# A change to a kernel

A Trainium2 kernel in raw Bass. Each change is traced through the code before it is run; then its result is given, and at the end why.

## The inputs

From the reference program:

~~~python
D_MODEL = 2048
BATCH = 1
SEQ = 512
DEPTH = 1
MEM_LEN = 256
MIX_W = D_MODEL
LRU_W = MIX_W // 4
LRU_BLOCKS = 4
LRU_CONV = 4
LRU_C = 8.0
ML_W = 3 * MIX_W // 8
ML_HEADS = 4
ML_DH = ML_W // ML_HEADS
ML_QKV_BLOCK = 4
ML_CONV = 4
ML_CHUNK = 128
MO_W = MIX_W - LRU_W - ML_W
MO_HEADS = 6
MO_DH = MO_W // MO_HEADS
MOBA_BLOCK = 256
MOBA_TOPK = 3
MOBA_Q_CHUNK = 16
XA_HEADS = 4
XA_DH = 128
XA_W = XA_HEADS * XA_DH
RMS_EPS = 1e-6
LN_EPS = 1e-5
NEG_INF = -1e30
SPLIT_SIZES = (LRU_W, LRU_W, ML_W, ML_W, ML_W, ML_HEADS, ML_HEADS, MO_W, MO_W, MO_W, MO_W)
IN_COLS = sum(SPLIT_SIZES)
SPLIT_POINTS = tuple(int(v) for v in np.cumsum(SPLIT_SIZES)[:-1])
N_MEM = 256
EPS = 1e-6
NEG = -1e30
POOL_WINDOWS = (2, 4, 8, 16)
POOL_GROUPS = 4
POOL_GW = D_MODEL // 8
POOL_W = POOL_GROUPS * POOL_GW
SWA_CONFIGS = ((128, 1), (512, 4), (2048, 16))
SWA_GROUPS = 3
SWA_HPG = 4
SWA_HEADS = SWA_GROUPS * SWA_HPG
HEAD_DIM = 128
SWA_QKV = SWA_HEADS * HEAD_DIM
BLK = 128
GLA_HEADS = 4
def setup_inputs(seed=0):
    out = dict(first_inputs(seed))
    for name, value in second_inputs(seed + 1).items():
        if name != "x":
            out[name + "_2"] = value
    return out
def setup_inputs(seed=0):
    import zlib
    import numpy as np
    out = dict(_drawn_inputs(seed))
    spreads = {}
    factors = {'lru_ba': 8.0,
     'lru_bx': 8.0,
     'ml_conv_b': 3.846,
     'ml_bi': 8.0,
     'ml_norm_g': 5.972,
     'xa_norm_g': 8.0,
     'mem_norm_g': 8.0,
     'g_mem_2': 8.0,
     'pool_scale_2': 21.849,
     'w_alpha_2': 4.757,
     'b_alpha_2': 8.0,
     'g_gla_2': 8.0,
     'w_br_swa_2': 3.183}
    for name, (base, spread) in spreads.items():
        noise = np.random.default_rng([zlib.crc32(name.encode()), seed]).standard_normal(out[name].shape)
        drawn = base * np.exp(spread * noise) if base else spread * noise
        out[name] = jnp.asarray(drawn.astype(out[name].dtype))
    for name, factor in factors.items():
        out[name] = (out[name] * factor).astype(out[name].dtype)
    return out
~~~

## The kernel

This version passes the check below. Parts that the changes do not touch are left out, as marked.

~~~python
from contextlib import ExitStack
import concourse.bass as bass
from concourse import mybir
ALU = mybir.AluOpType
ACT = mybir.ActivationFunctionType
AX = mybir.AxisListType.X
F32 = mybir.dt.float32
F32R = mybir.dt.float32r
U32 = mybir.dt.uint32
P = 128
T = 512
NT = T // P
D = 2048
KT = D // P
M = 256
# ... lines 16 to 28 left out
MO_HEADS, XA_HEADS, SWA_GROUPS, SWA_HPG, MEM_HEADS = 6, 4, 3, 4, 4
# ... lines 30 to 36 left out
M_REGION = 44480
# ... lines 38 to 47 left out
PARAM = {}
# ... lines 49 to 59 left out
NPARAM = _c
CAUSAL = [(0, t + 1) for t in range(NT)]
WINDOW = [(max(t - 1, 0), min(t + 1, 2)) for t in range(NT)]
FULL = [(0, 2)] * NT
SWA_COLS = (0, 896, 1408, 1920)
# ... lines 65 to 71 stand in the diff
        assert len(set(self.names)) == len(self.names)
    def value(self, name, task=0):
        return task * len(self.names) + self.names.index(name) + 1
class Chain:
    def __init__(self, eng, sem):
        self.eng, self.sem, self.base, self.n = eng, sem, 0, 0
# ... lines 78 to 81 left out
    def inc(self, ins):
        ins.then_inc(self.sem, 1)
        self.n += 1
    def enter(self, i, per):
        self.before = self.base + self.n
# ... lines 87 to 90 left out
def build(nc, a, out, stop=None):
    with ExitStack() as ctx:
        base = (nc.sbuf_base + 63) // 64 * 64
        place = [base]
        def take(size):
            at = place[0]
            place[0] += (size + 63) // 64 * 64
            return at
        def at(name, shape, offset, dt=F32):
            return nc.alloc_sbuf_tensor_at(name, shape, dt, offset=offset)
# ... lines 101 to 105 left out
        class Region:
            def __init__(self, *stretches):
                self.stretches = [list(s) for s in stretches]
            def __call__(self, name, shape, dt=F32):
                n = 4
                for d in shape[1:]:
                    n *= d
                n = (n + 63) // 64 * 64
                for s in self.stretches:
                    if s[0] + n <= s[1]:
                        s[0] += n
                        return at(name, shape, s[0] - n, dt)
                raise ValueError(f"no room for {name}: {n} in {self.stretches}")
# ... lines 119 to 123 left out
        m_at = take(M_REGION)
        m_end = m_at + M_REGION
# ... lines 126 to 129 left out
        k1, v1 = at("k1", [P, 4, M], kv1_at), at("v1", [P, 4, 2, P], kv1_at + 4096)
# ... lines 131 to 148 left out
        S = [psum(f"s{i}") for i in range(4)]
        TB = [psum("t0"), psum("t1")]
        def sem(name):
            return ctx.enter_context(nc.semaphore(name))
# ... lines 153 to 157 left out
        ht_ready, yh_ready = sem("ht_ready"), sem("yh_ready")
# ... lines 159 to 169 left out
        def wait(eng, ev, name, task=0):
# ... lines 171 to 186 left out
        l_xc, l_tr, l_ti, l_t, l_rd, l_q, l_a, l_s, l_h, l_tz, l_sz = [
            lru(f"l_{n}", [P, T]) for n in "xc tr ti t rd q a s h tz sz".split()]
        ml = Region((m_at, m_at + 27648), (m_at + 32768, m_end))
        mb = Region((m_at + 27648, m_at + 32768))
# ... lines 191 to 193 left out
        m_e = [at("m_e0", [P, 1280], xy_at + 10 * 2048), ml("m_e1", [P, 1280])]
# ... lines 195 to 198 left out
        m_wd, m_bdmask = at("m_wd", [P, 3, 6, 4], xy_at + 7 * 2048), at("m_bdmask", [P, P], xy_at + 8 * 2048)
        mr = Region((xy_at + 10 * 2048, xy_at + 16 * 2048))
        r_ig, r_f, r_b, r_r = [mr(f"r_{n}", [P, T]) for n in "ig f b r".split()]
        m_g, m_gc = mr("m_g", [P, T]), mr("m_gc", [P, NT, P])
        m_vc = m_uc
        mo = Region((m_at, m_end))
        a_v, a_q, a_k, a_vt, a_z = [mo(f"a_{n}", [P, T]) for n in "v q k vt z".split()]
        a_l, a_pt = mo("a_l", [P, 1280]), mo("a_pt", [P, 1280])
        a_st = mo("a_st", [P, 12])
        a_strip = mo("a_strip", [P, T])
# ... lines 209 to 220 stand in the diff
        x3u = at("x3u", [P, NT, T], lr_at + 4096 + 64)
        n_diag = at("n_diag", [P, NT, P], o_at)
        g_vt = at("g_vt", [P, NT, GLA_HEADS * GLA_DV], xy_at)
        gl = Region((kv1_at, kv1_at + 8192), (m_at + 32768, m_end), (xy_at + 16384, xy_at + 32768))
        g_kkt, g_at, g_mask = [gl(f"g_{n}", [P, NT, P]) for n in "kkt at mask".split()]
# ... lines 226 to 229 left out
        g_o = at("g_o", [P, NT, GLA_DV], gl.stretches[2][0])
        g_kt, g_kk, g_x, g_b, g_e, g_y, g_qt = [gl(f"g_{n}", [P, T]) for n in "kt kk x b e y qt".split()]
# ... lines 232 to 234 left out
        mg = Region((m_at + 32768, m_end))
        e_th, e_tmp = [mg("e_th0", [P, T]), mg("e_th1", [P, T])], mg("e_tmp", [P, T])
        yh = at("yh", [P, 8, T], m_at, F32R)
        yl = at("yl", [P, 8, T], m_at + 16384, F32R)
        y_f = at("y_f", [P, 8, T], m_at + 16384)
        sw = Region((m_at + 8192, m_at + 16384), (m_at + 24576, m_end), (kv1_at, kv1_at + 8192))
# ... lines 241 to 257 left out
        mm = Region((m_at + 32768, m_end), (kv1_at, kv1_at + 8192))
        c_q, c_z0, c_z1 = [mm(f"c_{n}", [P, T]) for n in "q z0 z1".split()]
        c_z = [c_z0, c_z1]
        c_st = mm("c_st", [P, 12])
        c_l = at("c_l", [P, 1024], kv1_at)
        c_pt = at("c_pt", [P, 1024], kv1_at + 4096)
        x3t = at("x3t", [P, NT, D], m_at)
        g_row = at("g_row", [P, D], m_at + 32768)
        y_tok = at("y_tok", [P, NT, D], xy_at)
# ... lines 267 to 269 left out
        x_r = small[:, 38:42]
        HT_X, HT_Y, HT_X1, HT_U, HT_H2, HT_MERGED = range(0, 6 * KT, KT)
        Z_X1 = 1
        YH_XA, YH_GLA, YH_SWA, YH_MEM, YH_POOL, YH_END = 0, 4, 12, 16, 20, 28
        A_MO, A_XA, A_MEM = 0, 6, 10
        def ready(n):
            return not isinstance(n, int) or n > 0
        def classes(t):
            return t.rearrange("p (i c b) -> p b c i", c=4, b=4)
        def need(eng, s, n):
            if ready(n):
# ... lines 281 to 288 stand in the diff
        par_pe, par_dve = sem("par_pe"), sem("par_dve")
        mem_t = [sem("mem_t0"), sem("mem_t1")]
        mem_hi, mem_ready = sem("mem_hi"), [sem("mem_ready0"), sem("mem_ready1")]
        in_ss, in_root, in_rec, in_diag, r_rows, r_mem_kept = [sem(f"in_{n}") for n in "ss root rec diag rows mem_kept".split()]
# ... lines 293 to 296 left out
        mlg_in, mlg_hi, mlg_ready, mlg_done = [sem(f"mlg_{n}") for n in "in hi ready done".split()]
        mlg_pe, mlg_act, mlg_dve = events("mlg_pe", "gates g"), events("mlg_act", "ln rows gc"), \
            events("mlg_dve", "rows")
        ml_pe = events("ml_pe", "qk0 v0 qk1 v1 qk2 la0 lb0 v2 o0 la1 o1 sa0 sb0 sc0 lb1 num0 o2 sa1 sb1 sc1 num1 "
                       "y0 y1 y2")
        ml_act = events("ml_act", "th0 q0 th1 vt0 q1 th2 vt1 q2 o0 f0 d0 vt2 o1 f1 d1 o2 z0 z1 root z2")
        ml_dve = events("ml_dve", "uc0 k0 v0 uc1 k1 v1 uc2 k2 v2 ot0 ot1 ea0 eb0 ec0 h0 ot2 ea1 eb1 ec1 h1 hn y")
        gla_pe = events("gla_pe", "kk at kv o ot")
        gla_wh, gla_zp, gla_ln, gla_bc, gla_ex = [sem(f"gla_{n}") for n in "wh zp ln bc ex".split()]
        gla_act = events("gla_act", "z0 z1 sq root hi0 hi1")
        gla_kkt_done, gla_qt = sem("gla_kkt_done"), sem("gla_qt")
        gla_dve = events("gla_dve", "kt kk at st o")
        gla_yd = events("gla_yd", "y0 y1")
        lr_in, lr_hi, lr_ready, glr_done, glr_kept = [sem(n) for n in "lr_in lr_hi lr_ready glr_done glr_kept".split()]
        gv_done, gv_act, gv_dve = sem("gv_done"), sem("gv_act"), sem("gv_dve")
        gf_in, x2_t, x2_sq, x2_sq3 = [sem(n) for n in "gf_in x2_t x2_sq x2_sq3".split()]
        x3_kept, x3_out, x2_ms, x2_root = [sem(n) for n in "x3_kept x3_out x2_ms x2_root".split()]
        h2_diag, r_pe, r_kept = [sem(n) for n in "h2_diag r_pe r_kept".split()]
# ... lines 315 to 323 left out
        yh_f, yh_hi = [sem(n) for n in "yh_f yh_hi".split()]
# ... lines 325 to 360 left out
            def unit(b, j, w, c):
                half(b, j, w[0:1024, bass.ds(c, P)])
                half(b, j + 1, w[1024:2048, bass.ds(c, P)])
# ... lines 364 to 536 left out
        def _(pe):
# ... lines 538 to 553 left out
            def unit(b, j, qb, q, cols=(0, T), fresh=None, among=None, behind={}):
                bank_wait(qb, q)
                dst = proj[q % 2][:, 0:cols[1] - cols[0]]
                f = None if fresh is None else (ht_ready, fresh)
                then = dict(behind) if among is None else {**behind, 8: among}
                ends = sorted({*then, 8, 16})
                for k0, k1 in zip([0] + ends, ends):
                    accumulate(b, j + k0 // 8, dst, range(k0, k1), k0 % 8, ht_hi, ht_lo, cols, k0 == 0, k1 == 16, f,
                               part=k1 % 8 > 0)
                    if k1 in then:
                        then[k1]()
            def taken(qb, q):
                pe.wait_ge(bank_free[q % 2], qb + q // 2 + 1)
            def transposes(dst, srcs):
                for n, src in enumerate(srcs):
                    k, m = src.shape
                    ins = pe.transpose(dst[0:m, n * P:n * P + k], src, ident[0:k, 0:k])
                return ins
            def blocks(tile, n=NT):
                return [tile[:, t * P:(t + 1) * P] for t in range(n)]
# ... lines 574 to 675 left out
            for pr in range(ML_PAIRS):
# ... lines 677 to 680 left out
                order = [0]
# ... lines 682 to 769 left out
                if pr == 0:
                    wait(pe, mlg_act, "rows")
                    transposes(TB[1], blocks(m_g)).then_inc(mlg_pe.sem, 1)
# ... lines 773 to 787 left out
            def scores(n, q, k, geo, k0=None, all_taken=None):
                pe.wait_ge(att_ok, n + 1)
                for t, (b0, nb) in enumerate(geo):
# ... lines 791 to 794 left out
                    pe.matmul(S[t][:, 0:nb * P], q[:, t * P:(t + 1) * P], k[:, b0 * P:(b0 + nb) * P],
                              start=True, stop=True).then_inc(att_s, 1)
            def probs_t(n, l, geo, ts):
                offs = [sum(g[1] for g in geo[:t]) * P for t in range(NT)]
                for t in ts:
                    pe.wait_ge(att_w, n * 4 + t + 1)
                    transposes(TB[t % 2], [l[:, offs[t] + x * P:offs[t] + (x + 1) * P] for x in range(geo[t][1])]
                               ).then_inc(att_p, 1)
            def values(n, l, pt, v, geo, begun=False):
                offs = [sum(g[1] for g in geo[:t]) * P for t in range(NT)]
                def product(t):
                    b0, nb = geo[t]
                    pe.wait_ge(att_c, n * 4 + t + 1)
                    for x in range(nb):
                        ins = pe.matmul(S[0][:, t * P:(t + 1) * P], v(b0 + x), pt[:, offs[t] + x * P:offs[t] + (x + 1) * P],
                                        start=x == 0, stop=x == nb - 1)
                    return ins
                if not begun:
                    probs_t(n, l, geo, range(2))
                for t in range(2):
                    product(t)
                    probs_t(n, l, geo, (t + 2,))
# ... lines 817 to 825 stand in the diff
            def tok(t):
                return lambda b: t[:, b * P:(b + 1) * P]
            def moba_head(b, qb, i, last=False):
                unit(b, 0, qb, 0)
                unit(b, 2, qb, 1)
                taken(qb, 0)
                v_t((att_y, i + 1), a_v)
# ... lines 833 to 836 left out
                def moba_probs():
                    pe.wait_ge(att_vc, i + 1)
                    probs_t(i, a_l, CAUSAL, range(2))
                unit(b, 6, qb, 3, behind={1: moba_scores} if last else {1: moba_scores, 14: moba_probs})
                if not last:
                    moba_values(i, True)
            def moba_values(i, begun=False):
                pe.wait_ge(att_vc, i + 1)
# ... lines 845 to 864 left out
            def token_sums(count, acc, dst):
                pe.wait_ge(norm_acc, count)
                for t in range(NT):
                    ins = pe.matmul(dst[:, 4 * t:4 * t + 4], acc[:, t * P:(t + 1) * P], ones[:, 0:4], start=True, stop=True)
# ... lines 869 to 898 stand in the diff
                        bank_wait(Q2["xwo"], q)
                    accumulate(wb, 0, proj[q][:], [kt], q + 2 * kt, o_hi, o_lo, (0, T), kt == 0, kt == 3,
                               (yh_ready, YH_XA), part=kt < 3, done=q == 1)
            unit(b, 0, qb, 0, fresh=HT_X1)
            token_sums(Z_X1 + KT, n_acc, TB[1])
# ... lines 904 to 927 stand in the diff
                pe.wait_ge(bank_free[1], Q2["xwo"] + 2 * g + 2)
                for t in range(NT):
                    if g:
                        pe.wait_ge(x3_kept, 4 * g - 3 + t)
                    transposes(S[t], [xy[:, 4 * g + n, t * P:(t + 1) * P] for n in range(4)]).then_inc(x2_t, 1)
            for n in range(2, KT):
                bank_wait(Q2["xwo"], n)
                accumulate(H4["xwo"], n // 2, proj[n % 2][:], range(4), n % 2, o_hi, o_lo, (0, T), True, True,
# ... lines 936 to 938 left out
            def v_rows(blk, t, kts):
                for kt in kts:
                    pe.wait_ge(lo_done, th(H4["gv"], kt))
                    pe.wait_ge(ht_ready, HT_U + kt + 1)
                    wh, wl = [w[:, kt % RING, blk * T:blk * T + T] for w in (w_hi, w_lo)]
                    for m, (x, w) in enumerate(((ht_hi, wh), (ht_lo, wh), (ht_hi, wl))):
                        ins = pe.matmul(VB[blk][t][:], x[:, kt, t * P:(t + 1) * P], w, start=kt == 0 and m == 0,
                                        stop=kt == KT - 1 and m == 2)
                    if blk == 1 and t == NT - 1:
# ... lines 948 to 985 left out
            def gla_o(i):
                wait(pe, gla_dve, "st", i)
# ... lines 988 to 1005 left out
            def gla_scores(i):
                wait(pe, gla_dve, "kk", i)
                transposes(TB[0], blocks(g_kk)).then_inc(gla_pe.sem, 1)
# ... lines 1009 to 1020 left out
            def low_rank():
                pe.wait_ge(lr_ready, 1)
                pe.wait_ge(gv_act, 2)
                narrow(TB[1][:], lr_w, 32, HT_H2).then_inc(glr_done, 1)
# ... lines 1025 to 1049 left out
            def merge(name, yh0, behind=None):
# ... lines 1051 to 1054 left out
                def four(i, begun=True, last=False):
                    b, qb = i * 3 + b0, i * 4 + q0
                    for t in range(4):
                        if t < 3 or not last:
                            unit(b, 2 + 3 * t, qb, 2 * t + 2)
                        if not t and not begun:
                            pe.wait_ge(yh_ready, yh0 + 8)
# ... lines 1062 to 1070 left out
            def swa_scores(qb, i, g):
# ... lines 1072 to 1074 left out
                else:
                    pe.wait_ge(yh_f, i + XA_HEADS)
# ... lines 1077 to 1097 left out
            def swa_probs(i, x):
# ... lines 1099 to 1102 left out
                transposes(TB[x % 2], [w_l[:, c:c + P] for c in range(c0, c1, P)]).then_inc(swa_pe.sem, 1)
            def swa_values(i, x):
                g = max(x - 1, 0)
                pe.wait_ge(att_vc, i * 3 + MO_HEADS + g + 1)
# ... lines 1107 to 1154 left out
            def merge_sm_four(i, first):
                b, qb = i * 5 + H4["merge_sm"], i * 8 + Q2["merge_sm"]
                for t in range(4):
# ... lines 1158 to 1161 left out
                    if first and t == 0:
                        pe.wait_ge(yh_ready, YH_MEM + 3)
                    for x in range(2):
                        bank_wait(qb, 4 * t + 2 + x)
                        if first and t == 0 and x:
                            pe.wait_ge(yh_ready, YH_MEM + 4)
# ... lines 1168 to 1215 left out
        def _(act):
# ... lines 1217 to 1232 left out
            def phase_end():
                phase[0] += 1
                act.wait_ge(act_chain, link.base + link.n)
                act.sem_inc(act_phase, 1)
# ... lines 1237 to 1246 left out
            def in_square(n):
# ... lines 1248 to 1256 left out
                act.activation(unread[:], src, ACT.Square, accum_out=r_in[:, n:n + 1]).then_inc(in_ss, 1)
# ... lines 1258 to 1263 left out
            for kt in range(KT):
# ... lines 1265 to 1272 left out
                if kt == 11:
                    act.wait_ge(in_ss, 8)
                    act.activation(r_in, r_in, ACT.Sqrt, scale=1.0 / D, bias=eps_rms).then_inc(in_root, 1)
# ... lines 1276 to 1308 left out
            act.activation(lru_half_c, lru_half_c, ACT.Ln, bias=ones[:, 0:1]).then_inc(lru_lam, 1)
# ... lines 1310 to 1327 left out
            def lru_gate(i):
                wait(act, lru_pe, "gates", i)
                link(act.activation(l_tr[:], S[0][:], ACT.Tanh, scale=0.5, bias=lru_hba[:, bass.ds(i, 1)]))
                act.activation(l_ti[:], S[1][:], ACT.Tanh, scale=0.5, bias=lru_hbx[:, bass.ds(i, 1)]).then_inc(lru_act.sem, 1)
                c = lru_half_c[:, bass.ds(i, 1)]
                act.activation(l_t[:], l_tr[:], ACT.Tanh, scale=c, bias=c).then_inc(lru_act.sem, 1)
# ... lines 1334 to 1353 left out
            for pr in range(ML_PAIRS):
                order = [0]
# ... lines 1356 to 1393 left out
                def ml_oz(x):
# ... lines 1395 to 1400 left out
                    act.sem_inc(free, 1)
# ... lines 1402 to 1404 left out
                def ml_far(hh):
                    wait(act, mlg_act, "gc")
                    wait(act, ml_pe, f"la{hh}", pr)
                    for kt in range(NT - 1):
                        ins = act.activation(m_ew(hh, kt, kt + 1, NT - 1 - kt), S[3][:, (kt + 1) * P:T], ACT.Exp,
                                             bias=m_gc[:, kt, 2 * pr + hh:2 * pr + hh + 1])
# ... lines 1411 to 1413 left out
                def ml_near(hh):
                    wait(act, ml_pe, f"lb{hh}", pr)
                    for kt in range(NT):
                        ins = act.activation(m_ew(hh, kt, kt), S[3][:, kt * P:(kt + 1) * P], ACT.Exp,
                                             bias=m_gc[:, kt, 2 * pr + hh:2 * pr + hh + 1])
# ... lines 1419 to 1423 left out
                if pr == 0:
# ... lines 1425 to 1429 left out
                    act.activation(r_b[0:4, :], r_b[0:4, :], ACT.Ln, bias=ones[0:4, 0:1]).then_inc(mlg_act.sem, 1)
# ... lines 1431 to 1439 left out
                if pr == 0:
                    wait(act, mlg_dve, "rows")
                    act.activation(m_g[64:68, :], r_ig[0:4, :], ACT.Exp).then_inc(mlg_act.sem, 1)
                ml_th(2)
                ml_ahead(4)
                if pr == 0:
                    wait(act, mlg_pe, "g")
                    act.activation(m_gc[:], TB[1][:].rearrange("p (c n) -> p c n", n=P), ACT.Copy).then_inc(mlg_act.sem, 1)
# ... lines 1448 to 1470 left out
            def exps(n, st, l, geo, masked):
                offs = [sum(g[1] for g in geo[:t]) * P for t in range(NT)]
                for t, (b0, nb) in enumerate(geo):
                    act.wait_ge(att_l, n * 4 + t + 1)
                    lt = l[:, offs[t]:offs[t] + nb * P]
                    act.activation(lt, lt if masked else S[t][:, 0:nb * P], ACT.Exp, bias=st[:, t:t + 1],
                                   accum_out=st[:, 4 + t:5 + t]).then_inc(att_e, 1)
            def weighted(n, st, l, geo):
                offs = [sum(g[1] for g in geo[:t]) * P for t in range(NT)]
                act.wait_ge(att_rc, n + 1)
                for t in range(NT):
                    lt = l[:, offs[t]:offs[t] + geo[t][1] * P]
                    act.activation(lt, lt, ACT.Copy, scale=st[:, 8 + t:9 + t]).then_inc(att_w, 1)
            def copies(n, pt, geo, ts=range(NT)):
                offs = [sum(g[1] for g in geo[:t]) * P for t in range(NT)]
                for t in ts:
                    nb = geo[t][1]
                    act.wait_ge(att_p, n * 4 + t + 1)
                    act.activation(pt[:, offs[t]:offs[t] + nb * P], TB[t % 2][:, 0:nb * P], ACT.Copy).then_inc(att_c, 1)
# ... lines 1490 to 1492 left out
            def moba_head(b, i, begun, last=False):
# ... lines 1494 to 1500 left out
                act.wait_ge(att_vt, i + 1)
                act.wait_ge(att_ok, i + 1)
                act.activation(a_vt[:], TB[0][:], ACT.Copy).then_inc(att_vc, 1)
# ... lines 1504 to 1515 left out
                act.wait_ge(att_y, i + 1)
# ... lines 1517 to 1524 left out
            act.wait_ge(att_y, MO_HEADS)
# ... lines 1526 to 1528 left out
            act.wait_ge(att_y, MO_HEADS + 1)
# ... lines 1530 to 1556 left out
            squares(xy[:, KT - 1, :], n_sq[:], Z_X1 + KT - 1)
            x1_highs(range(12, KT))
            ahead(H4["xq"], 1, 1)
            nt = {"rstd": n_rstd, "t": [n_t0, n_t1]}
            def xa_query(h):
# ... lines 1562 to 1580 stand in the diff
            act.activation(x_r, TB[1][:, 0:16].rearrange("p (t c) -> p t c", c=4)[:, :, 0], ACT.Sqrt, scale=1.0 / D,
                           bias=eps_rms).then_inc(norm_root, 1)
            act.dma_start(gf_row[:], a["final_norm_g"].rearrange("(o d) -> o d", o=1).to_broadcast([P, D])).then_inc(gf_in, 16)
# ... lines 1584 to 1602 stand in the diff
                act.wait_ge(x2_t, 4 * g + t + 1)
                need(act, x2_sq, 4 * g + t)
                act.activation(n_t0[:], S[t][:], ACT.Square, accum_out=n_ss[:, 4 * t + g:4 * t + g + 1]).then_inc(x2_sq, 1)
            def x3_square(g, t):
                act.wait_ge(x3_kept, 4 * g + t + 1)
                need(act, x2_sq3, 4 * g + t)
                k = 16 + 4 * t + g
                act.activation(n_t1[:], x3u[:, t, :], ACT.Square, accum_out=n_ss[:, k:k + 1]).then_inc(x2_sq3, 1)
# ... lines 1611 to 1613 left out
            for n in range(KT + 1):
                if n % 2 == 0 and n < KT:
                    ahead(H4["xwo"], n // 2, 1)
                elif n == KT - 1:
                    ahead(H4["gv"], 0, 1)
                elif n == KT:
# ... lines 1620 to 1648 left out
            def v_kept(blk):
                for t in range(2):
                    act.wait_ge(gv_done, 4 * blk + t + 1)
# ... lines 1652 to 1661 left out
            def merge(name, branch, parts=("first", "rest")):
                b0, q0 = H4[name], Q2[name]
                def gate(b, j, q, n, t):
                    unit_in(b, j + 1)
                    need(act, bank_free[1], q)
                    act.activation(e_th[t % 2][:], proj[0][:], ACT.Tanh, scale=0.5,
                                   bias=par[:, bass.ds(n + PARAM["b_merge"] + branch * KT, 1)]
# ... lines 1669 to 1689 left out
            def gla_root(i):
# ... lines 1691 to 1698 left out
                act.activation(g_rs, g_sq, ACT.Sqrt, scale=1.0 / GLA_DV, bias=eps_rms).then_inc(gla_act.sem, 1)
            def gla_kkt(i):
                wait(act, gla_pe, "kk", i)
                act.activation(g_kkt[:], TB[0][:].rearrange("p (c n) -> p c n", n=P), ACT.Copy).then_inc(gla_kkt_done, 1)
            def gla_logs(i):
# ... lines 1704 to 1709 left out
                act.activation(g_e[:], g_e[:], ACT.Ln, bias=ones[:, 0:1]).then_inc(gla_ln, 1)
# ... lines 1711 to 1753 left out
            def swa_high(i):
                act.wait_ge(yh_f, i + XA_HEADS + 1)
                act.activation(yh[:, bass.ds(i, 1), :], w_z[:].rearrange("p (a n) -> p a n", a=1), ACT.Copy
                               ).then_inc(yh_hi, 1)
# ... lines 1758 to 1785 left out
            def swa_copy(i, x):
                wait(act, swa_pe, f"p{x}", i)
                c0, c1 = SWA_SETS[x]
                act.activation(w_pt[:, x % 2, 0:c1 - c0], TB[x % 2][:, 0:c1 - c0], ACT.Copy).then_inc(swa_act.sem, 1)
# ... lines 1790 to 1793 left out
            def swa_head(b, i, before):
                for g in range(SWA_GROUPS + 1):
# ... lines 1796 to 1812 left out
                    act.wait_ge(att_vt, i * 3 + MO_HEADS + g + 1)
                    act.activation(w_vt[:, g, :], TB[0][:], ACT.Copy).then_inc(att_vc, 1)
# ... lines 1815 to 1817 left out
                act.activation(w_wt, w_wt, ACT.Exp).then_inc(swa_act.sem, 1)
                unit_in(b, 19)
                act.wait_ge(yh_ready, i + YH_SWA)
# ... lines 1821 to 1830 left out
            def mem_high(i):
                act.wait_ge(yh_f, i + 9)
                act.activation(yh[:, i + 4, :], c_z[i % 2][:], ACT.Copy).then_inc(yh_hi, 1)
            for i in range(MEM_HEADS):
# ... lines 1835 to 1841 left out
                act.wait_ge(att_s, (i + A_MEM) * 4)
# ... lines 1843 to 1847 left out
                if i > 1:
                    act.wait_ge(yh_ready, i - 1 + YH_MEM)
# ... lines 1850 to 1852 left out
            def merge_sm_gate(b, qb, i, t, x):
                unit_in(b, 5 * t + 1 + 2 * x)
                need(act, bank_free[x], qb + 2 * t)
                act.activation(e_th[x][:], proj[x][:], ACT.Tanh, scale=0.5,
                               bias=par[:, bass.ds(i * 4 + PARAM["b_merge"] + (1, 3)[x] * KT + t, 1)]
# ... lines 1858 to 1867 left out
            act.wait_ge(yh_ready, YH_MEM + n)
# ... lines 1869 to 1883 left out
            for g in range(POOL_GROUPS):
                for u in range(4):
# ... lines 1886 to 1891 left out
                    else:
                        x = u - 2
                        if g or x:
                            act.wait_ge(yh_ready, YH_POOL + 2 * g + x)
# ... lines 1896 to 1943 left out
        def _(dve):
            link = Chain(dve, dve_chain)
            MUL, ADD, SUB, MAX, MIN = ALU.mult, ALU.add, ALU.subtract, ALU.max, ALU.min
# ... lines 1947 to 2105 left out
            for pr in range(ML_PAIRS):
                order = [0]
# ... lines 2108 to 2217 left out
                dve.sem_inc(ml_var, 1)
# ... lines 2219 to 2241 left out
            def logits(n, st, l, geo, strip=None, slope=None, s0=0):
                offs = [sum(g[1] for g in geo[:t]) * P for t in range(NT)]
                for t, (b0, nb) in enumerate(geo):
                    dve.wait_ge(att_s, n * 4 + t + 1)
# ... lines 2246 to 2251 left out
                    dve.tensor_reduce(st[:, t:t + 1], src, AX, MAX, negate=True).then_inc(att_l, 1)
            def keys(k, bank, free):
                for t in range(NT):
                    tt = slice(t * P, (t + 1) * P)
                    dve.tensor_copy(k[:, tt], bank[:, tt]).then_inc(att_k if t < NT - 1 else free, 1)
            def inverted(n, st):
                dve.wait_ge(att_e, n * 4 + NT)
                dve.reciprocal(st[:, 8:12], st[:, 4:8]).then_inc(att_rc, 1)
            link(dve.tensor_scalar(a_strip[:], dist[:], 0.0, MASKED, ALU.is_gt, MUL))
            link(dve.tensor_tensor(a_strip[:], a_strip[:], dist[:], ADD))
            dve.sem_inc(att_ok, 1)
            dve.sem_inc(att_y, 1)
# ... lines 2264 to 2268 left out
            def moba_gate(i):
                wait(dve, moz_act, "z", i)
                link(dve.scalar_tensor_tensor(a_z[:], a_z[:], 1.0, proj[1][:], ADD, MUL))
                dve.sem_inc(bank_free[1], 1)
            def moba_y(i):
                dve.wait_ge(att_o, i + 1)
                dve.scalar_tensor_tensor(xy[:, i + 10, :], a_z[:], 0.5, S[0][:], MUL, MUL).then_inc(att_y, 1)
                dve.wait_ge(att_y, i + 2)
                dve.sem_inc(att_ok, 1)
# ... lines 2278 to 2326 left out
            x1_lows(range(12, KT))
            dve.wait_ge(norm_root, 1)
            link(dve.reciprocal(x_r, x_r))
            def rounded(y, hi, lo, y_from):
# ... lines 2331 to 2364 stand in the diff
            def x3_rows(g, t):
                dve.wait_ge(x2_sq, 4 * g + t + 1)
                if g and t == 0:
                    dve.wait_ge(x3_out, 16 * g)
# ... lines 2369 to 2410 left out
            def v_kept(blk):
                for t in range(2, NT):
                    if blk == 1 and t == NT - 1:
                        unit_in(H4["gv"], KT - 1)
                    else:
                        dve.wait_ge(gv_done, 4 * blk + t + 1)
                    dve.tensor_scalar(g_vt[:, t, blk * T:blk * T + T], VB[blk][t][:], r_h2[:, t:t + 1], None, MUL
                                      ).then_inc(gv_dve if blk else bank_free[t - 2], 1)
# ... lines 2419 to 2432 left out
            dve.tensor_copy(g_lr[:], TB[1][0:32, :]).then_inc(glr_kept, 1)
            def gla_gate(i, x):
                wait(dve, gla_act, f"z{x}", i)
                link(dve.scalar_tensor_tensor(g_z[:, x, :], g_z[:, x, :], 1.0, proj[x][:], ADD, MUL))
                dve.sem_inc(bank_free[x], 1)
# ... lines 2438 to 2458 left out
            def gla_tiles(i):
# ... lines 2460 to 2463 left out
                for x in range(2):
                    wait(dve, gla_act, f"hi{x}", i)
                    y = y_f[:, 2 * i + x, :]
                    dve.tensor_tensor(yl[:, 2 * i + x, :], y, yh[:, 2 * i + x, :].bitcast(F32), SUB).then_inc(yh_ready, 1)
            def gla_decay(i):
                dve.wait_ge(gla_ln, i + 1)
                link(dve.scalar_tensor_tensor(g_x[:], g_x[:], 0.0, g_e[:], MIN, SUB))
                for h in range(2):
                    tt = slice(h * 256, h * 256 + 256)
# ... lines 2473 to 2478 left out
            for i in range(GLA_HEADS):
# ... lines 2480 to 2499 left out
                dve.sem_inc(bank_free[1], 1)
                dve.sem_inc(gla_dve.sem, 1)
# ... lines 2502 to 2505 left out
                wait(dve, gla_pe, "at", i)
# ... lines 2507 to 2564 left out
            def swa_keys(g):
                bank, free = proj[g % 2], bank_free[g % 2]
                for t in range(NT):
                    tt = slice(t * P, (t + 1) * P)
# ... lines 2569 to 2573 left out
            def swa_logits(i, g):
                slope = swa_slopes[:, bass.ds(i + 4 * g, 1)]
                if g:
# ... lines 2577 to 2580 left out
                    dve.tensor_reduce(w_far[:, 8 * g - 8:8 * g - 4], lt, AX, MAX, negate=True).then_inc(swa_dve.sem, 1)
                    return
                for t, (b0, nb) in enumerate(WINDOW):
# ... lines 2584 to 2587 left out
                    dve.tensor_reduce(w_near[:, t:t + 1], lt, AX, MAX, negate=True).then_inc(swa_dve.sem, 1)
# ... lines 2589 to 2617 left out
            def swa_classes(i):
# ... lines 2619 to 2622 left out
                dve.tensor_reduce(w_ac, sel, AX, ADD).then_inc(swa_dve.sem, 1)
            def swa_y(i):
# ... lines 2625 to 2627 left out
                dve.wait_ge(yh_f, i + XA_HEADS + 1)
                rounded(w_z[:], yh[:, i, :], yl[:, i, :], i + XA_HEADS + 1)
            def swa_head(b, i, before):
# ... lines 2631 to 2639 left out
                dve.sem_inc(bank_free[1], 1)
# ... lines 2641 to 2646 left out
            dve.wait_ge(yh_ready, YH_SWA + 4)
            phase_end()
            def mem_y(i):
                dve.wait_ge(att_o, i + A_MEM + 1)
                dve.scalar_tensor_tensor(c_z[i % 2][:], c_z[i % 2][:], 0.5, S[0][:], MUL, MUL).then_inc(yh_f, 1)
                dve.wait_ge(yh_f, i + 9)
                dve.sem_inc(att_ok, 1)
            def mem_low(i):
                dve.wait_ge(yh_f, i + 9)
                rounded(c_z[i % 2][:], yh[:, i + 4, :], yl[:, i + 4, :], i + 9)
            for i in range(MEM_HEADS):
                if i:
                    mem_y(i - 1)
                wait(dve, mem_act, "z", i)
# ... lines 2661 to 2669 stand in the diff
            dve.wait_ge(yh_ready, YH_MEM + 4)
            phase_end()
            with dve.Fori(0, 4) as i:
                link.enter(i, 8)
                b, qb = i * 5 + H4["merge_sm"], i * 8 + Q2["merge_sm"]
# ... lines 2675 to 2687 left out
            for tile in (*p_u, *p_s):
                link.inc(dve.memset(tile[:, 0:16], 0.0))
# ... lines 2690 to 2693 left out
            for g in range(POOL_GROUPS):
# ... lines 2695 to 2711 left out
                for x in range(2):
                    wait(dve, pool_act, f"z{x}", g)
                    link(dve.scalar_tensor_tensor(p_z[:], p_z[:], 1.0, proj[x][:], ADD, MUL))
                    dve.sem_inc(bank_free[x], 1)
# ... lines 2716 to 2720 left out
                    dve.scalar_tensor_tensor(yl[:, 2 * g + x, :], p_z[:], 0.5, yh[:, 2 * g + x, :].bitcast(F32), MUL, SUB
                                             ).then_inc(yh_ready, 1)
            dve.wait_ge(yh_ready, YH_END)
# ... lines 2724 to 2733 left out
            dve.sem_inc(merged_done, 1)
            lows(xy, HT_MERGED, 0.5, range(6))
            merged(15, b, qb, 3, False, 11)
            dve.sem_inc(merged_done, 1)
# ... lines 2738 to 2753 left out
            for t in range(NT):
                dve.wait_ge(y2_act, 13 + t)
                dve.tensor_reduce(y_v[:, t:t + 1], y_ss[:, 4 * t:4 * t + 4], AX, ADD).then_inc(fin_ss, 1)
                dve.tensor_tensor(y_tok[:, t, 3 * T:], BANKS[1][t][:], g_row[:, 3 * T:], MUL).then_inc(y2_dve, 1)
                dve.wait_ge(fin_root, t + 1)
                dve.reciprocal(y_r[:, t:t + 1], y_v[:, t:t + 1]).then_inc(fin_rstd, 1)
# ... lines 2760 to 2787 left out
~~~

## The check

Each version is built for the chip and then run in the instruction-level simulator with its race detector on. The run must end, and the outputs must be finite and agree with the reference within bounds. A version can fail by a data race, a semaphore race, a deadlock, NaN or inf, wrong values, a read of memory that it has not written, or a refusal by the build. The simulator fills memory that was never written with NaN and refuses most reads of bytes that still belong to an earlier tile. The race detector takes semaphore waits and drains, with what follows from them, as order. Queue order serves between TensorE's matmuls and transposes, except in the row-tile case below; on another engine it does not order a compute instruction's write after an earlier compute instruction's read, whatever the distance. It also counts as data races, when nothing orders them, two engines on one PSUM bank and 32-partition quadrant, reads included; two matmuls from different row tiles of one tiling mode into one bank and quadrant; and two Pool instructions in which different Q7 cores both read or both write the same 16 partitions, the cores being counted from each operand's start partition. A wait on an engine's compute instruction covers its earlier compute instructions. Most reads of SBUF or PSUM bytes last written under another tensor's name are refused, padding included.

## Change 1, to the kernel above

~~~diff
--- before.py
+++ after.py
@@ -65,7 +65,8 @@
 SWA_SETS = ((0, 384), (384, 896), (896, 1408), (1408, 1920))
 X_LOADS = (2, 4, 5, 6)
 IN_SQUARES = {1: 0, 2: 1, 5: 4, 6: 2, 7: 3, 8: 5, 9: 6, 10: 7}
-XA_ORDER = [[(h + x) % NT for x in range(NT)] for h in range(XA_HEADS)]
+XA_SCORES = ((0, 1), (2, 3), (0, 1), (3, 0))
+XA_OUT = (0, 2, 1, 2)
 class Events:
     def __init__(self, sem, names):
         self.sem, self.names = sem, names.split()
@@ -209,12 +210,14 @@
         nrm = Region((m_at, m_end))
         n_acc, n_sq, n_x0, n_x1, n_rstd, n_t0, n_t1 = [
             nrm(f"n_{n}", [P, T]) for n in "acc sq x0 x1 rstd t0 t1".split()]
-        b_q, b_o = nrm("b_q", [P, T]), nrm("b_o", [P, T])
-        b_st = nrm("b_st", [P, 12])
-        b_l, b_pt = nrm("b_l", [P, 1024]), nrm("b_pt", [P, 1024])
-        o_at = nrm.stretches[0][0]
-        o_hi, o_lo = nrm("o_hi", [P, 4, T], F32R), nrm("o_lo", [P, 4, T], F32R)
-        n_ss = nrm("n_ss", [P, 48])
+        b_q = nrm("b_q", [P, T])
+        b_st = [nrm(f"b_st{i}", [P, 12]) for i in range(2)]
+        b_l = [nrm("b_l0", [P, 1024]), at("b_l1", [P, 1024], m_at + 8192)]
+        b_pt = nrm("b_pt", [P, 1024])
+        o_at = m_at + 13 * 2048 + 64
+        behind_x3 = Region((o_at, m_end))
+        o_hi, o_lo = behind_x3("o_hi", [P, 4, T], F32R), behind_x3("o_lo", [P, 4, T], F32R)
+        n_ss = behind_x3("n_ss", [P, 48])
         gf_row = at("gf_row", [P, D], m_at)
         lr_at = m_at + 7 * 2048
         lr_raw, lr_w = at("lr_raw", [P, KT, 16], lr_at), at("lr_w", [P, KT * 32 + 96], lr_at + 1024, F32R)
@@ -281,8 +284,8 @@
                 eng.wait_ge(s, n)
         att_s, att_l, att_e, att_p, att_c = [sem(f"att_{n}") for n in
                                              "scores logits exps probs_t probs_copied".split()]
-        att_o, att_ok, att_ot, att_y, att_vt, att_vc = [sem(f"att_{n}") for n in
-                                                        "out out_kept out_t y v_t v_copied".split()]
+        att_o, att_ok, att_y, att_vt, att_vc = [sem(f"att_{n}") for n in
+                                                        "out out_kept y v_t v_copied".split()]
         att_k, att_rc, att_w = [sem(f"att_{n}") for n in "k sums_inverted weighted".split()]
         norm_sum, norm_root, norm_t, norm_hi = [sem(f"norm_{n}") for n in "sum root t hi".split()]
         norm_sq, norm_acc = sem("norm_sq"), sem("norm_acc")
@@ -817,9 +820,6 @@
                 for t in range(2, NT):
                     ins = product(t)
                 ins.then_inc(att_o, 1)
-            def out_t(n, o):
-                pe.wait_ge(att_ok, n + 2)
-                transposes(TB[0], blocks(o)).then_inc(att_ot, 1)
             def v_t(y, v):
                 pe.wait_ge(*y)
                 transposes(TB[0], blocks(v)).then_inc(att_vt, 1)
@@ -869,30 +869,41 @@
                 ins.then_inc(norm_sum, 1)
             b, qb, wb = H4["xq"], Q2["xq"], H4["xwo"]
             def xa_scores(h):
-                n = A_XA + h
                 taken(qb, h)
-                for t in XA_ORDER[h]:
-                    if t == XA_ORDER[h][-1]:
-                        pe.wait_ge(att_ok, n + 1)
-                    pe.matmul(S[t][:, 0:M], b_q[:, t * P:(t + 1) * P], k1[:, h, :], start=True, stop=True).then_inc(att_s, 1)
-            def xa_values(h):
-                n, order = A_XA + h, XA_ORDER[h]
-                def product(x):
-                    t = order[x]
-                    pe.wait_ge(att_c, n * 4 + x + 1)
+                for x in range(2):
+                    if h == 0:
+                        pe.wait_ge(att_ok, A_XA + 1)
+                    elif h == 2:
+                        pe.wait_ge(yh_ready, YH_XA + 1)
+                    elif h == 3:
+                        pe.wait_ge(att_e, (A_XA + 2) * 4 + 2)
+                    for t in (2 * x, 2 * x + 1):
+                        ins = pe.matmul(S[XA_SCORES[h][x]][:, t % 2 * M:t % 2 * M + M], b_q[:, t * P:(t + 1) * P], k1[:, h, :],
+                                        start=True, stop=True)
+                    ins.then_inc(att_s, 2)
+            def xa_probs(h, ts):
+                n = (A_XA + h) * 4
+                for t in ts:
+                    pe.wait_ge(att_w, n + t + 1)
+                    if t >= 2:
+                        pe.wait_ge(att_c, n + t - 1)
+                    transposes(TB[t % 2], [b_l[h % 2][:, (2 * t + blk) * P:(2 * t + blk + 1) * P] for blk in range(2)]
+                               ).then_inc(att_p, 1)
+            def xa_products(h, ts):
+                if h == 3 and 0 in ts:
+                    pe.wait_ge(yh_ready, YH_XA + 2)
+                for t in ts:
+                    pe.wait_ge(att_c, (A_XA + h) * 4 + t + 1)
                     for blk in range(2):
-                        ins = pe.matmul(S[h][:, t * P:(t + 1) * P], b_pt[:, (2 * t + blk) * P:(2 * t + blk + 1) * P],
-                                        v1[:, h, blk, :], start=blk == 0, stop=blk == 1)
-                    return ins
-                for x, t in enumerate(order):
-                    pe.wait_ge(att_e, n * 4 + x + 1)
-                    if x >= 2:
-                        pe.wait_ge(att_c, n * 4 + x - 1)
-                    transposes(TB[x % 2], [b_l[:, (2 * t + blk) * P:(2 * t + blk + 1) * P] for blk in range(2)]
-                               ).then_inc(att_p, 1)
-                    if x:
-                        product(x - 1)
-                product(NT - 1).then_inc(att_o, 1)
+                        ins = pe.matmul(S[XA_OUT[h]][:, t * P:(t + 1) * P], v1[:, h, blk, :],
+                                        b_pt[:, (2 * t + blk) * P:(2 * t + blk + 1) * P], start=blk == 0, stop=blk == 1)
+                if NT - 1 in ts:
+                    ins.then_inc(att_o, 1)
+            def xa_turn(h):
+                xa_products(h, (0,))
+                xa_probs(h, (2,))
+                xa_products(h, (1,))
+                xa_probs(h, (3,))
             def xwo_part(kt):
                 for q in range(2):
                     if kt == 0:
@@ -904,24 +915,25 @@
             unit(b, 2, qb, 1)
             pe.wait_ge(att_y, MO_HEADS + 1)
             xa_scores(0)
-            unit(b, 4, qb, 2)
-            xa_values(0)
-            xa_scores(1)
-            unit(b, 6, qb, 3, among=lambda: out_t(A_XA, b_o))
+            unit(b, 4, qb, 2, behind={4: lambda: xa_scores(1), 13: lambda: xa_probs(0, range(2))})
+            xa_turn(0)
+            xa_products(0, (2, 3))
+            unit(b, 6, qb, 3, behind={6: lambda: xa_scores(2), 13: lambda: xa_probs(1, range(2))})
             pe.wait_ge(yh_ready, YH_XA + 1)
-            xa_values(1)
-            xa_scores(2)
-            out_t(A_XA + 1, b_o)
+            xa_turn(1)
+            xa_scores(3)
+            xa_products(1, (2, 3))
+            xa_probs(2, range(2))
             xwo_part(0)
+            xa_turn(2)
             pe.wait_ge(yh_ready, YH_XA + 2)
-            xa_values(2)
-            xa_scores(3)
-            out_t(A_XA + 2, b_o)
             xwo_part(1)
+            xa_products(2, (2, 3))
+            xa_probs(3, range(2))
+            xa_turn(3)
+            xa_products(3, (2, 3))
             pe.wait_ge(yh_ready, YH_XA + 3)
-            xa_values(3)
             xwo_part(2)
-            out_t(A_XA + 3, b_o)
             xwo_part(3)
             def x2_rows(g):
                 pe.wait_ge(bank_free[0], Q2["xwo"] + 2 * g + 2)
@@ -1562,19 +1574,22 @@
                 unit_in(H4["xq"], 2 * h + 1)
                 act.wait_ge(att_s, 4 * (A_XA + h))
                 act.activation(b_q[:], proj[h % 2][:], ACT.Copy, scale=HEAD_SCALE).then_inc(bank_free[h % 2], 1)
-            def xa_exps(h):
-                for x, t in enumerate(XA_ORDER[h]):
-                    act.wait_ge(att_l, (A_XA + h) * 4 + x + 1)
-                    act.activation(b_l[:, t * M:(t + 1) * M], S[t][:, 0:M], ACT.Exp, bias=b_st[:, t:t + 1],
-                                   scale=x_r[:, t:t + 1], accum_out=b_st[:, 4 + t:5 + t]).then_inc(att_e, 1)
-            def xa_copies(h):
-                for x, t in enumerate(XA_ORDER[h]):
-                    act.wait_ge(att_p, (A_XA + h) * 4 + x + 1)
-                    act.activation(b_pt[:, t * M:(t + 1) * M], TB[x % 2][:, 0:M], ACT.Copy).then_inc(att_c, 1)
+            def xa_exps(h, ts=range(NT)):
+                st = b_st[h % 2]
+                for t in ts:
+                    act.wait_ge(att_l, (A_XA + h) * 4 + 2 * (t // 2) + 2)
+                    act.activation(b_l[h % 2][:, t * M:(t + 1) * M], S[XA_SCORES[h][t // 2]][:, t % 2 * M:t % 2 * M + M],
+                                   ACT.Exp, bias=st[:, t:t + 1], scale=x_r[:, t:t + 1], accum_out=st[:, 4 + t:5 + t]
+                                   ).then_inc(att_e, 1)
+            def xa_copies(h, ts):
+                for t in ts:
+                    act.wait_ge(att_p, (A_XA + h) * 4 + t + 1)
+                    act.activation(b_pt[:, t * M:(t + 1) * M], TB[t % 2][:, 0:M], ACT.Copy).then_inc(att_c, 1)
             def xa_high(h):
-                act.wait_ge(att_ot, h + 1)
-                act.activation(o_hi[:, h, :], TB[0][:], ACT.Copy).then_inc(yh_hi, 1)
-            act.sem_inc(att_w, NT * XA_HEADS)
+                act.wait_ge(att_o, A_XA + h + 1)
+                act.activation(o_hi[:, h, :], S[XA_OUT[h]][:], ACT.Copy).then_inc(yh_hi, 1)
+            def xa_weighted(h):
+                weighted(A_XA + h, b_st[h % 2], b_l[h % 2], FULL)
             xa_query(0)
             ahead(H4["xq"], 2)
             act.wait_ge(norm_sum, 1)
@@ -1584,19 +1599,28 @@
             xa_query(1)
             ahead(H4["xq"], 4)
             xa_exps(0)
-            xa_copies(0)
+            xa_weighted(0)
+            xa_exps(1)
+            xa_weighted(1)
+            xa_copies(0, (0, 1))
             xa_query(2)
+            xa_copies(0, (2, 3))
+            xa_high(0)
             ahead(H4["xq"], 6)
-            xa_exps(1)
-            xa_high(0)
-            xa_copies(1)
+            xa_exps(2)
+            xa_weighted(2)
+            xa_copies(1, (0, 1))
             xa_query(3)
-            xa_exps(2)
+            xa_copies(1, (2, 3))
+            xa_exps(3, (0, 1))
             xa_high(1)
-            xa_copies(2)
-            xa_exps(3)
+            xa_copies(2, (0, 1))
+            xa_exps(3, (2, 3))
+            xa_copies(2, (2, 3))
+            xa_weighted(3)
+            xa_copies(3, (0, 1))
             xa_high(2)
-            xa_copies(3)
+            xa_copies(3, (2, 3))
             xa_high(3)
             act.dma_start(lr_raw[:], w2[:, C_GLR:C_GLR + 16].rearrange("(k p) n -> p k n", p=P)).then_inc(lr_in, 16)
             def x2_square(g, t):
@@ -2331,34 +2355,30 @@
                 dve.wait_ge(yh_hi, y_from)
                 dve.tensor_tensor(lo, y, hi.bitcast(F32), SUB).then_inc(yh_ready, 1)
             def xa_logits(h):
-                for x, t in enumerate(XA_ORDER[h]):
-                    dve.wait_ge(att_s, (A_XA + h) * 4 + x + 1)
-                    link(dve.tensor_reduce(b_st[:, t:t + 1], S[t][:, 0:M], AX, MAX, negate=True))
-                    dve.tensor_tensor(b_st[:, t:t + 1], b_st[:, t:t + 1], x_r[:, t:t + 1], MUL).then_inc(att_l, 1)
-            def xa_out(h):
-                dve.wait_ge(att_o, A_XA + h + 1)
-                link(dve.reciprocal(b_st[:, 8:12], b_st[:, 4:8]))
-                for t in range(NT):
-                    tt = slice(t * P, (t + 1) * P)
-                    ins = dve.tensor_scalar(b_o[:, tt], S[h][:, tt], b_st[:, 8 + t:9 + t], None, MUL)
-                    if t < NT - 1:
-                        link.inc(ins)
-                ins.then_inc(att_ok, 1)
+                st = b_st[h % 2]
+                for x in range(2):
+                    dve.wait_ge(att_s, (A_XA + h) * 4 + 2 * x + 2)
+                    two = S[XA_SCORES[h][x]][:].rearrange("p (t n) -> p t n", n=M)
+                    link(dve.tensor_reduce(st[:, 2 * x:2 * x + 2], two, AX, MAX, negate=True))
+                    dve.tensor_tensor(st[:, 2 * x:2 * x + 2], st[:, 2 * x:2 * x + 2], x_r[:, 2 * x:2 * x + 2], MUL
+                                      ).then_inc(att_l, 2)
+            def xa_inverted(h):
+                inverted(A_XA + h, b_st[h % 2])
             def xa_low(h):
-                rounded(TB[0][:], o_hi[:, h, :], o_lo[:, h, :], h + 1)
-            dve.sem_inc(att_rc, XA_HEADS)
+                rounded(S[XA_OUT[h]][:], o_hi[:, h, :], o_lo[:, h, :], h + 1)
             xa_logits(0)
-            xa_out(0)
+            xa_inverted(0)
             xa_logits(1)
+            xa_inverted(1)
             xa_low(0)
-            xa_out(1)
             xa_logits(2)
+            xa_inverted(2)
+            xa_logits(3)
             xa_low(1)
-            xa_out(2)
-            xa_logits(3)
+            xa_inverted(3)
             xa_low(2)
-            xa_out(3)
             xa_low(3)
+            dve.sem_inc(att_ok, XA_HEADS)
             dve.sem_inc(yh_f, XA_HEADS)
             link.inc(dve.memset(lr_w[:, KT * 32:].bitcast(F32), 0.0))
             dve.wait_ge(gf_in, 16)
@@ -2661,9 +2681,9 @@
                 link(dve.scalar_tensor_tensor(c_z[i % 2][:], c_z[i % 2][:], 1.0, proj[1][:], ADD, MUL))
                 dve.sem_inc(bank_free[1], 1)
                 logits(i + A_MEM, c_st, c_l, FULL)
-                inverted(i + A_MEM, c_st)
                 if i:
                     mem_low(i - 1)
+                inverted(i + A_MEM, c_st)
             n = MEM_HEADS - 1
             mem_y(n)
             mem_low(n)
~~~

### Trace

**Step 1. The hunks.**
- Constants: `XA_ORDER` goes. `XA_SCORES` and `XA_OUT` map heads to S banks.
- Allocation: `b_o` goes, `b_st` and `b_l` double, `b_l1` is placed at m_at+8192, and `o_at` becomes fixed.
- Semaphores: `att_ot` goes.
- PE helpers: `out_t` goes. Scores are paired with `then_inc(att_s, 2)`, the values operands are swapped, and waits are new.
- PE sequence: head parts move into `behind=`.
- ACT helpers: exps per pair, `weighted`, copies, and `xa_high` reading S. The bulk `att_w` increment goes.
- ACT sequence is reordered.
- DVE: paired logits, `inverted`, `xa_low` from S, the bulk `att_rc` increment gone, and a bulk `att_ok` increment new.
- Mem loop on DVE: `inverted` moves after `mem_low(i-1)`.

**Step 2. Space and aliasing.** Offsets from m_at:
- Seven n tiles end at 14336 and `b_q` at 16384. `b_st` takes 16384..16512, `b_l0` 16512..20608, `b_pt` 20608..24704.
- `o_at` = 26688, the old value. `o_lo` ends at 43072 and `n_ss` at 43264, below 44480.
- `b_l1` takes 8192..12288, over `n_rstd` and `n_t0`. `gf_row` ends at exactly 8192, so its early DMA does not touch it.

Could DVE still be reading `n_t0`? The first `b_l1` write is `xa_exps(1)`, behind an `att_l` wait on a DVE instruction issued after `x1_lows`. A wait covers earlier ones. `x2_square` writes `n_t0` only after `x2_t`, so PE has finished with `b_l1`. A later reader of `n_rstd` is not printed.

**Step 3. `lr_w` memset.** Bytes 17408..17792 now lie in `b_l0`, not `b_o`. The memset follows `xa_low(3)`, which waits `yh_hi` 4, which follows `att_o` 10. All ACT writes and PE reads of `b_l0` precede it. The `lr_raw` DMA over `b_q` also follows `att_o` 10.

**Step 4. Counts.** At the start `att_s`, `att_l`, `att_e`, `att_p`, `att_c` and `att_w` are 24, `att_rc` and `att_o` 6, `att_ok` 7.
- Head 0: scores raise `att_s` to 26 and 28, and DVE waits for exactly these. `att_l` goes to 26 and 28; ACT waits `2*(t//2)+2`.
- `inverted(6)` waits `att_e` 28 and gives `att_rc` 7, what `weighted` needs.
- Head 3 ends at 40, with `att_rc` and `att_o` 10. `att_ok` becomes 7+4=11, the value mem's first wait needs.

Is an increment of 2 on a compute instruction legal? The Trainium skill's overview says compute semaphores step by 1. No printed compute `then_inc` uses 2, though `then_inc` takes a value. This remains a build risk, not a finding.

**Step 5. Operands.** `matmul(S, v1[:, h, blk, :], b_pt[...])` gives dims by tokens. That is what `o_hi` held after the old transpose. Every group closes with blk 1 before the next start, so the bank-wide bit clearing in the skill's PSUM page destroys no open sum. Two score blocks fill 0:256 and 256:512. `two` is [P,2,256] and reduces to [P,2]. `rounded` has one PSUM input. The weights are now divided before the product, which gives the same value.

**Step 6. S banks, PE against readers.**
- Head 0 writes S0 and S1 after `att_ok` 7. DVE reads S1 while ACT reads S0: different banks.
- Head 1 writes S2 and S3, free since moba.
- Products 0 into S0 wait `att_c` 25. ACT's copy follows exps(0) and exps(1), so S0 is free.
- Head 2 scores into S0 and S1 wait `yh_ready` 1. The low reading S0 is done, and S1 was done at exps(0).
- Products 1 into S2 wait `att_c` 29, after exps(1).
- Head 3 scores go to S3, then S0. `att_e` 34 means exps(2) t=0,1 left S0, and ACT then reads S1 only. DVE's earlier read is covered through `att_l`.
- Products 2 into S1 wait `att_c` 33, after exps(2).
- Products 3 into S2 wait `yh_ready` 2, so high(1) and low(1) are over.
- `x2_rows` follows `xwo_part(3)`, which needs `yh_ready` 4. That clears all four banks.

**Step 7. TB, `b_pt`, `b_l`, `b_st`.** `xa_probs(1, range(2))` has no `att_c` wait for TB0 and TB1. Does ACT still read them? PE has already waited 27 and 28 in products(0,(2,3)). The same holds for heads 2 and 3 with 32 and 36. `copies(h)` overwrites `b_pt` after an `att_p` that follows the previous head's products on PE.

`exps(2)` rewrites `b_l0` after ACT waited `att_p` 28, and `exps(3)` rewrites `b_l1` after 32. `inverted(2)` rewrites st 8:12 after `att_e` 36, past weighted(0) on ACT. `weighted` reads exps' output through `att_rc`, itself after `att_e`, so ACT's own RAW is ordered.

**Step 8. Deadlock walk.**
- Unit 2: scores(1) at 4 needs query(1), which precedes ACT's ahead(4). At 13 probs(0) need weighted(0), which needs only scores(0). ACT passes exps(1) and weighted(1), then copies(0,(0,1)). Query(2) needs unit 2's end, reachable.
- Turn(0) needs copies(0,(0,1)); products 2,3 need copies(0,(2,3)), after query(2). `att_o` 7 releases high(0), then ahead(6).
- Unit 3: scores(2) at 6 needs query(2) and low(0). DVE passed inverted(1), since exps(1) precedes copies(0) on ACT. Probs(1) at 13 need weighted(1), done.
- After unit 3, turn(1) needs copies(1,(0,1)), behind weighted(2), available. Scores(3) need query(3), behind only those copies.
- high(1) needs `att_o` 8 after copies(1,(2,3)). exps(3,(0,1)) need DVE logits(3), before low(1). Copies(2,(0,1)) need probs(2), issued before `xwo_part(0)`.
- `yh_ready` 2 needs low(1), reachable. Inverted(3) needs exps(3,(2,3)). Weighted(3) precedes probs(3)'s need. High(2) needs `att_o` 9, issued before probs(3).

No cycle appears. Cut points {4,8,13,16} and {6,8,13,16} give legal `accumulate` ranges.

**Step 9. Mem reorder.** `inverted(i)` now follows `mem_low(i-1)`, which waits `mem_high(i-1)`. If ACT ran weighted(i) before mem_high(i-1), both would stop. The ACT lines are left out. DVE does `mem_y(i-1)` before waiting for z(i) and before logits(i), so mem_high(i-1) can precede exps(i). Nothing printed contradicts it.

**Step 10. Weighing.** No printed line shows a fault. The remaining risks are the mem order (deadlock), the increment by 2 (build) and an unseen user of `n_rstd` or `att_ot`. The riskiest new access is head 3's score write into S0, closed by `pe.wait_ge(att_e, (A_XA + 2) * 4 + 2)`. The forecast is a pass.

Verdict before the run: it passes the check (chance of passing: 80 in 100).

### Result

The version passed the check. It also gave the right result on a Trainium2 chip.

## Why change 1 passed

A near version failed with a data race:

~~~text
RaceCondition: Single-core race (core 0)
WRITE(x3u_142) without proper synchronization with prior op READ(o_hi_136) which is PE instruction #4646, but this WRITE is only synchronized with PE instructions through #4631.
Prior Instruction I-5535 :  PE Matmult out=[dt.float32@proj1_set:[[512, 128], [1, 512]]] in=[dt.float32r@o_hi_136_set:[[2048, 128], [1, 512]], dt.float32r@w_lo_50_set+3200:[[4096, 128], [1, 128]]] start_tensor_calc=False stop_tensor_calc=False tile_size=(128, 128) tile_position=(0, 0) 
[cut]
~~~

From that version to this one:

~~~diff
--- before.py
+++ after.py
@@ -215,7 +215,8 @@
         b_l = [nrm("b_l0", [P, 1024]), at("b_l1", [P, 1024], m_at + 8192)]
         b_pt = nrm("b_pt", [P, 1024])
-        o_at = nrm.stretches[0][0]
-        o_hi, o_lo = nrm("o_hi", [P, 4, T], F32R), nrm("o_lo", [P, 4, T], F32R)
-        n_ss = nrm("n_ss", [P, 48])
+        o_at = m_at + 13 * 2048 + 64
+        behind_x3 = Region((o_at, m_end))
+        o_hi, o_lo = behind_x3("o_hi", [P, 4, T], F32R), behind_x3("o_lo", [P, 4, T], F32R)
+        n_ss = behind_x3("n_ss", [P, 48])
         gf_row = at("gf_row", [P, D], m_at)
         lr_at = m_at + 7 * 2048
~~~

The easiest place to break was the allocation. `x3u` starts at `lr_at + 4096 + 64` = m_at+18496 and spans 4·512·4 = 8192 bytes, so it ends at m_at+26688. The new line `o_at = m_at + 13 * 2048 + 64` is also m_at+26688, so `o_hi` begins exactly where `x3u` ends. The old layout reached the same offset: nine 2048-byte tiles, a 64-byte `b_st` and two 4096-byte tiles.

The near version kept `o_at = nrm.stretches[0][0]`. With `b_o` and `b_l1` out of the region and a second `b_st` in it, that is 16384+128+8192 = m_at+24704, so `x3u[:, 3, :]` (24640..26688) covers 1984 bytes of `o_hi[:, 0, :]`. The message names that pair: a write of `x3u_142` against the read of `o_hi_136` by PE instruction #4646, synchronized only through #4631. The read's other operand is `w_lo_50`, likely a product of the `range(2, KT)` loop, which runs among the x3 writes. The writer is cut off, likely DVE's `x3_rows`.

The deciding rule comes from the check and the message: a write over bytes that another engine reads needs a semaphore wait covering the read. Here disjoint bytes remove that need. The bank, operand and counter orders also hold in the printed lines. The simulator and chip runs both passed.

The trace in hindsight. Step 2 decided it only in part. It computed "`o_at` = 26688, the old value" and the right ends, 43072 and 43264, but never placed `x3u` (18496..26688), the tile whose end makes that offset necessary. Step 10 named head 3's score write into S0 as riskiest; its wait, `att_e` 34, does close it.

Step 4's doubt about `then_inc(att_s, 2)`, against the skill overview's "compute semaphores by 1", is settled for this version by build, simulator and chip. The doubt about an unseen `att_ot` user is settled too, and the simulator found no conflicting `n_rstd` reader. Step 9 rested on left-out ACT lines; the run shows that the mem order ends. Step 8 also relied on unprinted parts of `accumulate` and `ahead`.

To carry over. When tiles are removed from or added to a region whose running cursor also places a later buffer, recompute that buffer's start in bytes and compare it with every fixed-offset tile live at the same time, here `x3u` against `o_hi`.
